# A change to a kernel

A Trainium2 kernel in Tile. Each change is traced through the code before it is run; then its result is given, and at the end why.

## The inputs

From the reference program:

~~~python
D_MODEL = 1024
BATCH = 1
SEQ = 1024
DEPTH = 1
CHUNK = 64
N_LEFT_CHUNKS = 8
HEAD_DIM = 64
N_HEADS_A = 8
N_HEADS_B = 8
WIDTH_A = N_HEADS_A * HEAD_DIM
WIDTH_B = N_HEADS_B * HEAD_DIM
MIX_WIDTH = WIDTH_A + WIDTH_B
MAX_REL = 128
Q_BLOCK = 128
D_FF = 2816
CONV_WIDTH = 3
EPS = 1e-6
NEG_INF = -1e30
kernel_name = "hybrid_chunked_stickbreaking_convffn"
_drawn_inputs = setup_inputs
def setup_inputs(seed: int = 0) -> dict:
    key = jax.random.key(seed)
    ks = jax.random.split(key, 16)
    f32 = jnp.float32
    x = jax.random.normal(ks[0], (BATCH, SEQ, D_MODEL), f32)
    norm1_g = 1.0 + 0.02 * jax.random.normal(ks[1], (DEPTH, D_MODEL), f32)
    w_in = jax.random.normal(ks[2], (DEPTH, D_MODEL, 3 * MIX_WIDTH), f32) * D_MODEL ** -0.5
    rel_bias = 0.1 * jax.random.normal(ks[3], (DEPTH, N_HEADS_A, 2 * MAX_REL + 1), f32)
    norm_a_g = 1.0 + 0.02 * jax.random.normal(ks[4], (DEPTH, WIDTH_A), f32)
    norm_b_g = 1.0 + 0.02 * jax.random.normal(ks[5], (DEPTH, WIDTH_B), f32)
    w_out = jax.random.normal(ks[6], (DEPTH, MIX_WIDTH, D_MODEL), f32) * MIX_WIDTH ** -0.5
    norm2_g = 1.0 + 0.02 * jax.random.normal(ks[7], (DEPTH, D_MODEL), f32)
    w_ffn_in = jax.random.normal(ks[8], (DEPTH, D_MODEL, 2 * D_FF), f32) * D_MODEL ** -0.5
    conv_w = jax.random.normal(ks[9], (DEPTH, CONV_WIDTH, 2 * D_FF), f32) * CONV_WIDTH ** -0.5
    conv_b = 0.01 * jax.random.normal(ks[10], (DEPTH, 2 * D_FF), f32)
    w_ffn_out = jax.random.normal(ks[11], (DEPTH, D_FF, D_MODEL), f32) * D_FF ** -0.5
    final_g = 1.0 + 0.02 * jax.random.normal(ks[12], (D_MODEL,), f32)
    return {"x": x, "norm1_g": norm1_g, "w_in": w_in, "rel_bias": rel_bias,
            "norm_a_g": norm_a_g, "norm_b_g": norm_b_g, "w_out": w_out,
            "norm2_g": norm2_g, "w_ffn_in": w_ffn_in, "conv_w": conv_w,
            "conv_b": conv_b, "w_ffn_out": w_ffn_out, "final_g": final_g}
def setup_inputs(seed=0):
    import zlib
    import numpy as np
    out = dict(_drawn_inputs(seed))
    spreads = {}
    factors = {'norm_a_g': 5.319, 'norm_b_g': 5.129, 'norm2_g': 5.023, 'conv_b': 8.0, 'final_g': 2.887}
    for name, (base, spread) in spreads.items():
        noise = np.random.default_rng([zlib.crc32(name.encode()), seed]).standard_normal(out[name].shape)
        drawn = base * np.exp(spread * noise) if base else spread * noise
        out[name] = __import__('jax').numpy.asarray(drawn.astype(out[name].dtype))
    for name, factor in factors.items():
        out[name] = (out[name] * factor).astype(out[name].dtype)
    return out
~~~

## The kernel

This version passes the check below. Parts that the changes do not touch are left out, as marked.

~~~python
from contextlib import ExitStack, contextmanager
import concourse.bass as bass
import concourse.tile as tile
from concourse import mybir
from concourse._compat import with_exitstack
from concourse.masks import make_identity
F32 = mybir.dt.float32
F32R = mybir.dt.float32r
BF16 = mybir.dt.bfloat16
AF = mybir.ActivationFunctionType
ALU = mybir.AluOpType
AX = mybir.AxisListType
P = 128
T = 1024
D = 1024
KT = 8
G = 2
GW = 512
FF = 2816
NF = FF // P
EPS = 1e-6
NEG = -1e30
K_ORDER = (tuple(range(8)), (0, 4, 1, 5, 2, 6, 3, 7))
RING = 7
POOL_I = (0, 3, 6)
T_SLOTS = {
    "t2": ("s0", "s1", "s2", "s3"), "t3": ("s11", "s6", "h1", "l1"), "t4": ("h2", "l2", "x4", "x5"),
}
CHUNKS = (range(5), range(5, 10))
LAST = ((0, 3), (3, 6), (6, 8))
ORDER_B = (0, 7, 1, 6, 2, 5, 3, 4)
POOLD = (2, 6)
POOLM = (2,)
RATE_B, LEAD_B = 32.0, 8.0
RATES_A, LEAD_A = (25.0, 25.0, 25.0, 25.0), 4.0
DRAIN = 1.6
EARLY = 2
SQ_LAG = 2
WARM = 10
TAIL_A = (6, 8, 4)
X2_TAGS = ("h1", "l1", "h2", "l2", "x4", "x5", "h0", "l0")
H2_TAGS = {0: ("x6", "x7"), 1: ("x0", "x1"), 2: ("x2", "x3")}
C_G1, C_G2, C_GY, C_GF, C_W0, C_W1, C_W2, C_CB, C_TB = 0, 8, 16, 24, 32, 76, 120, 164, 208
C_N = 216
def r32(ap):
    return ap.bitcast(F32)
@with_exitstack
def tile_hybrid_block(
    ctx: ExitStack,
    tc: tile.TileContext,
    xT: bass.AP,
    consts: bass.AP,
    toep: bass.AP,
# ... lines 54 to 59 left out
):
    nc = tc.nc
    V, S, PE, GP = nc.vector, nc.scalar, nc.tensor, nc.gpsimd
    cp = ctx.enter_context(tc.tile_pool(name="cp", bufs=1))
    wp = ctx.enter_context(tc.tile_pool(name="wp", bufs=2))
    ps = ctx.enter_context(tc.tile_pool(name="ps", bufs=2, space=bass.MemoryType.PSUM))
    dp = ctx.enter_context(tc.tile_pool(name="dp", bufs=1, space=bass.MemoryType.DRAM))
    pools = {}
    @contextmanager
    def stage(name):
        with tc.tile_pool(
            name=f"{name}p", bufs=2, space=bass.MemoryType.PSUM, reuse_waits="tile"
        ) as pools["psum"]:
            with tc.tile_pool(name=f"{name}s", bufs=2, reuse_waits="tile") as pools["sbuf"]:
                yield
    def big(name):
        return pools["psum"].tile([P, 2 * GW], F32, tag="big", name=name)
    def zbank(name):
        return pools["psum"].tile([P, GW], F32, tag="z", name=name, bufs=4)
    def med(name):
        return ps.tile([P, GW], F32, tag="med", name=name)
    def pj(name):
        return ps.tile([P, GW], F32, tag="pj", name=name)
    def one(tag, name, dt=F32, shape=(P, T), pool=cp):
        return pool.tile(list(shape), dt, tag=tag, name=name)
    cst = one("cst", "cst", shape=(P, C_N))
    nc.scalar.dma_start(cst, consts)
    def c1(off):
        return cst[:, off : off + 1]
    ident = one("ident", "ident", shape=(P, P))
    make_identity(nc, ident)
    ones = one("ones", "ones", shape=(P, P))
    GP.memset(ones, 1.0)
    first = one("first", "first", BF16)
    GP.memset(first, 0.0)
    GP.tensor_copy(first[:, :P], ident)
    eps = one("eps", "eps", shape=(P, 1))
    GP.memset(eps, EPS)
    def sub(out, a, b, eng=None):
        (eng or V).tensor_tensor(out=out, in0=a, in1=r32(b), op=ALU.subtract)
    def split(hi, lo, src, eng=None):
        S.copy(hi, src)
        sub(lo, src, hi, eng)
    def weights(src, name, pool=wp, tags=("wh", "wl"), eng=None, raw=None, lo_eng=None, bufs=None):
        if raw is None:
            raw = wp.tile([P, D], F32, tag="wr", name=f"{name}_r", bufs=1)
        if src is not None:
            (eng or nc.sync).dma_start(raw, src)
        hi = pool.tile([P, D], F32R, tag=tags[0], name=f"{name}_h", bufs=bufs)
        lo = pool.tile([P, D], F32R, tag=tags[1], name=f"{name}_l", bufs=bufs)
        split(hi, lo, raw, lo_eng)
        return hi, lo
    def rows(g):
        return slice(g * GW, (g + 1) * GW)
    def mm3(outs, wh, wl, sl, mh, ml, first, last, groups=(0, 1)):
        for i, (w, t) in enumerate(((wh, mh), (wh, ml), (wl, mh))):
            for o, g in zip(outs, groups):
                PE.matmul(
                    o, w[:, sl], t[:, rows(g)],
                    start=first and i == 0, stop=last and i == 2,
                )
    def cols(k):
        return slice(k * P, (k + 1) * P)
    def root(r, sums, width):
        S.activation(r, sums, AF.Sqrt, bias=eps, scale=1.0 / width)
        V.reciprocal(r, r)
    def totals(sums, nc_, name):
        o = med(f"{name}_ms")
        for n, s in enumerate(sums):
            for c in range(nc_):
                PE.matmul(
                    o[:, 2 * c : 2 * c + 2], s[:, cols(c)], ones[:, :2],
                    start=n == 0 and c == 0, stop=n == len(sums) - 1, skip_group_check=True,
                )
        return o[:, : 2 * nc_].rearrange("p (c u) -> p c u", u=2)[:, :, 0]
    def rstd(sums, c0, c1, width, rn, name):
        root(rn[:, c0:c1], totals(sums, c1 - c0, name), width)
    def across(ob, rn, c0, c1):
        for c in range(c0, c1):
            PE.transpose(ob[:, cols(c - c0)], rn[:, c : c + 1].to_broadcast([P, P]), ident)
    def spread(rn, c0, c1, rb, name):
        ob = med(f"{name}_rb")[:, : (c1 - c0) * P]
        across(ob, rn, c0, c1)
        S.copy(rb, ob)
    def hpair(k, name, tags=None):
        th, tl = tags or (f"h{k}", f"l{k}")
        return one(th, f"{name}h{k}", F32R), one(tl, f"{name}l{k}", F32R)
    rn1 = one("rn1", "rn1", shape=(P, 8))
    rn2 = one("rn2", "rn2", shape=(P, 8))
    rn3 = one("rn3", "rn3", shape=(P, 8))
    with tc.tile_pool(name="kp", bufs=2) as kp:
        rb1 = kp.tile([P, T], F32, tag="rb", name="rb1", bufs=1)
        def work(tag, name, dt=F32):
            return pools["sbuf"].tile([P, 2 * GW], dt, tag=tag, name=name)
        def half_work(tag, name, dt=F32, bufs=4):
            return pools["sbuf"].tile([P, GW], dt, tag=tag, name=name, bufs=bufs)
        def slot(k, name, dt=F32):
            return one(f"x{k}", name, dt, pool=cp if k < 8 else kp) if k < 8 else kp.tile(
                [P, T], dt, tag=f"x{k}", name=name, bufs=1
            )
# ... lines 160 to 163 left out
        zero = kp.tile([P, 2 * GW], BF16, tag="tmp", name="zero")
# ... lines 165 to 168 left out
        def preload(src, name, tag, pool=wp, tags=("wh", "wl"), bufs=None):
            return weights(src, name, pool, tags, raw=work(tag, f"{name}_r"), bufs=bufs)
        halves = (slice(0, GW), slice(GW, T))
        raw = work("wa", "q0_r")
        pre = {12: (wp.tile([P, D], F32R, tag="wh", name="q0_h"), wp.tile([P, D], F32R, tag="wl", name="q0_l"))}
        t0 = slot(0, "xin0")
        nc.sync.dma_start(raw[:, halves[0]], w_in[12][:, halves[0]])
        nc.sync.dma_start(t0[:, halves[0]], xT[0][:, halves[0]])
        nc.sync.dma_start(t0[:, halves[1]], xT[0][:, halves[1]])
        nc.sync.dma_start(raw[:, halves[1]], w_in[12][:, halves[1]])
        hh, hl, sums, xin = [], [], [], []
        def enter(k, r):
            a, b, t = hh[k][:, r], hl[k][:, r], xin[k][:, r]
            S.activation(a, t, AF.Copy, scale=c1(C_G1 + k))
            V.scalar_tensor_tensor(
                out=b, in0=t, scalar=c1(C_G1 + k), in1=r32(a), op0=ALU.mult, op1=ALU.subtract
            )
        def square(k):
            t = xin[k]
            if k % 2:
                GP.tensor_tensor(out=t, in0=t, in1=t, op=ALU.mult)
            else:
                S.activation(t, t, AF.Square)
            if k < 2:
                sums.append(t)
            else:
                V.tensor_tensor(out=sums[k % 2], in0=sums[k % 2], in1=t, op=ALU.add)
        for k in range(KT):
            xin.append(slot(k, f"xin{k}") if k else t0)
            if k:
                nc.sync.dma_start(xin[k], xT[k])
            a, b = hpair(k, "hT")
            hh.append(a)
# ... lines 202 to 213 left out
        for k in range(KT - SQ_LAG, KT):
            square(k)
        tc.keep_in_program_order(S.preload_act_table_set("sqrt_and_others"))
        pre[0] = preload(w_v[0], "v0_0", "wa", kp, ("y1", "y2"), 1)
        pre[1] = preload(w_v[1], "v0_1", "wb", kp, ("x10", "x11"), 1)
        def project(ct, outs, name):
            wh, wl = weights(w_in[ct], name, lo_eng=GP)
            for g in range(G):
                for k in range(KT):
                    mm3(outs[g : g + 1], wh, wl, cols(k), hh[k], hl[k], k == 0, k == KT - 1, (g,))
                    yield 0.65
        def scaled(o, g, scale, name):
            f = kp.tile([P, GW], F32, tag="tmp", name=f"{name}_f{g}")
            V.scalar_tensor_tensor(
                out=f, in0=o, scalar=scale, in1=rb1[:, rows(g)], op0=ALU.mult, op1=ALU.mult
            )
            return f
        A, B = slice(0, 64), slice(64, 128)
        qk_of, v_of = {}, {}
        def stack_q(n, outs):
            s = 6 * (n % 2)
            qa, qb = slot(s, f"qa{n}", F32R), slot(s + 1, f"qb{n}", F32R)
            for g in range(G):
                f, r = scaled(outs[g], g, 0.125, f"q{n}"), rows(g)
                S.copy(qa[A, r], f[A, :])
                S.copy(qb[B, r], f[B, :])
                sub(qa[B, r], f[A, :], qa[A, r])
                sub(qb[A, r], f[B, :], qb[B, r])
                yield
            qk_of[n] = [qa, qb]
        def stack_k(n, outs):
# ... lines 245 to 247 left out
            for g in range(G):
# ... lines 249 to 252 left out
                    for t, h, l in ((ka, A, la), (kb, B, lb), (ka, B, la), (kb, A, lb)):
                        sub(l[h, r], f[A if t is ka else B, :], t[h, r])
                else:
                    GP.tensor_copy(ka[A, r], f[A, :])
                    GP.tensor_copy(kb[B, r], f[B, :])
                    nc.sync.dma_start(r32(ka[B, r]), r32(ka[A, r]))
                    nc.sync.dma_start(r32(kb[A, r]), r32(kb[B, r]))
                    sub(la[A, r], f[A, :], ka[A, r])
                    sub(lb[B, r], f[B, :], kb[B, r])
                    nc.sync.dma_start(r32(la[B, r]), r32(la[A, r]))
                    nc.sync.dma_start(r32(lb[A, r]), r32(lb[B, r]))
                yield
            qk_of[n] += [ka, kb, la, lb]
        def project_qk(n):
            base, p = (12, n) if n < 4 else (0, n - 4)
            for ct, what, stack in ((base + p, "q", stack_q), (base + 4 + p, "k", stack_k)):
                outs = [pj(f"{what}{n}_p{g}") for g in range(G)]
                wh, wl = weights(w_in[ct], f"{what}{n}", lo_eng=GP)
                st = stack(n, outs)
                steps = [(g, k) for g in range(G) for k in range(KT)]
                if n == 7 and what == "k":
                    steps = [(g, k) for ks in (range(4, 8), range(4)) for g in range(G) for k in ks]
                count, ready = [0] * G, 0
                for i, (g, k) in enumerate(steps):
                    if n == 7 and what == "k" and i in (KT, KT + 4):
                        prepare_b(rbb_of[0], i // 4 - 2)
                    count[g] += 1
                    last = count[g] == KT
                    mm3(outs[g : g + 1], wh, wl, cols(k), hh[k], hl[k], count[g] == 1, last, (g,))
                    yield 0.65
                    ready += last
                    while ready and at["qk"] >= n - 2:
                        next(st)
                        ready -= 1
                while ready:
                    if at["qk"] >= n - 2:
                        next(st)
                        ready -= 1
                    else:
                        yield None
                next(st, None)
        def project_v(n):
            u0 = 2 * (n // 2)
            us = [pre[i] if n == 0 else weights(w_v[u0 + i], f"v{n}_{i}", lo_eng=GP) for i in range(2)]
            for i in range(2):
                v_of[n + i] = kp.tile([P, T], F32, tag="v", name=f"v{n + i}", bufs=4)
            for half_t in range(2):
                os = [pj(f"v{n}_p{half_t}_{i}") for i in range(2)]
                for u, (wh, wl) in enumerate(us):
                    for t4 in range(4):
                        t = 4 * half_t + t4
                        ov = os[t4 // 2][:, (t4 % 2) * 256 : (t4 % 2) * 256 + 256]
                        for k in range(4 * u, 4 * u + 4):
                            sl = slice((k % 4) * 256, (k % 4) * 256 + 256)
                            for i, (a, b) in enumerate(((hh, wh), (hl, wh), (hh, wl))):
                                PE.matmul(
                                    ov, a[k][:, cols(t)], b[:, sl],
                                    start=k == 0 and i == 0 and t4 % 2 == 0,
                                    stop=k == KT - 1 and i == 2, skip_group_check=True,
                                )
                        for tt in (t - 1, t) if u == 1 and t4 % 2 else ():
                            for i in range(2):
                                c = (tt % 2) * 256 + i * P
# ... lines 316 to 320 left out
        HS = (A, B)
        class BlockB:
            def __init__(self, n, i):
                self.n, self.i, self.nk, self.nm = n, i, KT - i, f"b{n}_{i}"
                self.z, self.a, self.at = [None] * 2, [None] * 2, [None] * 2
            def scores(self, h):
                i, nk = self.i, self.nk
                qa, qb, ka, kb, la, lb = qk_of[self.n]
                q, k, l = ((qa, ka, la), (qb, kb, lb))[h]
                z = big(f"z{self.nm}_{h}")
                w = nk * P
                at, parts = {
                    1: (P, ((0, 2 * P, -P),)), 5: (192, ((192, 320, 0), (GW, 320, 320))),
                }.get(nk, (0, ((0, GW, 0), (GW, w - GW, GW)) if nk > 4 else ((0, w, 0),)))
                for o, n, k0 in parts:
                    ks = slice(i * P + k0, i * P + k0 + n)
                    PE.matmul(z[:, o : o + n], q[:, cols(i)], k[:, ks], start=True, stop=False)
                    PE.matmul(z[:, o : o + n], q[:, cols(i)], l[:, ks], start=False, stop=True)
                z = z[:, at : at + w]
                a = b_acts.pop(0)
                b_acts.append(a)
                self.a[h] = a
                S.activation(a[:, 1:w], z[:, 1:], AF.Sigmoid)
                S.activation(z, z, AF.Sigmoid, scale=-1.0)
                V.tensor_tensor_scan(
                    out=z, data0=z, data1=first[:, :w], initial=0.0, op0=ALU.mult, op1=ALU.add
                )
                V.tensor_tensor(out=a[:, 1:w], in0=z[:, : w - 1], in1=a[:, 1:w], op=ALU.mult)
            def turn(self, h):
                at = self.at[h] = pools["sbuf"].tile([P, T], F32, tag="pt", name=f"t{self.nm}_{h}", bufs=3)
                for b0 in range(0, self.nk, 4):
                    tp = med(f"tp{self.nm}_{h}_{b0}")
                    m = min(4, self.nk - b0)
                    for b in range(m):
                        PE.transpose(tp[:, cols(b)], self.a[h][:, cols(b0 + b)], ident)
                    S.copy(at[:, b0 * P : (b0 + m) * P], tp[:, : m * P])
            def output(self):
                i, nk = self.i, self.nk
                v, y = v_of[self.n], yb_of[self.n]
                yy = med(f"y{self.nm}")
                for j in range(nk):
                    for h in range(2):
                        off = (i + j) * P + h * 64
                        PE.matmul(
                            yy[HS[h], :P], v[:, off : off + 64], self.at[h][:, cols(j)],
                            start=j == 0, stop=j == nk - 1,
                        )
                V.tensor_copy(y[:, cols(i)], yy[:, :P])
        def load_bias(p):
            bias = kp.tile([P, 2, 2 * P], F32, tag="eb", name=f"bias{p}")
            nc.sync.dma_start(bias, toep[:, 2 * p : 2 * p + 2, :])
            for h in range(2):
                V.tensor_scalar(
                    out=bias[:, h, :], in0=bias[:, h, :], scalar1=c1(C_TB + 2 * p + h),
                    scalar2=None, op0=ALU.subtract,
                )
                GP.memset(bias[64:128, h, 0:64], NEG)
            return bias
        class BlockA:
            def __init__(self, p, i):
                self.p, self.i, self.n = p, i, p + 4
                self.nk = min(KT - i, 5)
                self.cost = self.nk / 30
                self.pr = [None, None]
            def scores(self, h):
                p, i, nk = self.p, self.i, self.nk
                qa, qb, ka, kb, la, lb = qk_of[self.n]
                q, k, l = ((qa, ka, la), (qb, kb, lb))[h]
                bias, qs, nm = bias_of[p], cols(i), f"a{p}_{i}_{h}"
                s = big(f"s{nm}").rearrange("p (b c) -> p b c", b=2)
                if nk == 5:
                    regions = [(s[:, b, :320], i * P + b * 320, 320) for b in range(2)]
                    full = s[:, :, :320]
                    near = s[:, 0, : 2 * P]
                elif nk == 1:
                    regions = [(s[:, 0, : 2 * P], (i - 1) * P, 2 * P)]
                    full = near = s[:, 0, P : 2 * P]
                else:
                    regions = [(s[:, 0, : nk * P], i * P, nk * P)]
                    full = s[:, 0, : nk * P]
                    near = s[:, 0, : 2 * P]
                for o, k0, kw in regions:
                    PE.matmul(o, q[:, qs], k[:, k0 : k0 + kw], start=True, stop=False)
                    PE.matmul(o, q[:, qs], l[:, k0 : k0 + kw], start=False, stop=True)
                if nk == 5:
                    V.memset(s[0:64, 1, 256:320], NEG)
                bb = bias[:, h, :] if nk > 1 else bias[:, h, :P]
                V.tensor_tensor(out=near, in0=near, in1=bb, op=ALU.add)
                st = kp.tile([P, 4], F32, tag="st", name=f"st{nm}", bufs=4)
                V.tensor_reduce(
                    out=st[:, 0:1], in_=full, axis=AX.XY if nk == 5 else AX.X, op=ALU.max,
                    negate=True,
                )
                pr = pools["sbuf"].tile([P, 5 * P], F32, tag="ws", name=f"p{nm}", bufs=3)
                po = pr[:, : nk * P]
                if nk == 5:
                    po = po.rearrange("p (b c) -> p b c", b=2)
                S.activation(po, full, AF.Exp, bias=st[:, 0:1], accum_out=st[:, 1:2])
                V.reciprocal(st[:, 2:3], st[:, 1:2])
                S.activation(pr[:, : nk * P], pr[:, : nk * P], AF.Copy, scale=st[:, 2:3])
                self.pr[h] = pr
            def turn(self, h):
                nk, nm = self.nk, f"a{self.p}_{self.i}"
                m = min(nk, 4)
                if h == 0:
                    self.pt = pools["sbuf"].tile([P, 10, P], F32, tag="pt", name=f"pt{nm}")
# ... lines 427 to 429 left out
                S.copy(self.pt[:, 4 * h : 4 * h + m, :], tp[:, : m * P])
                if h == 1 and nk == 5:
                    tp = med(f"tp{nm}_2")
                    for b in range(2):
                        PE.transpose(tp[:, cols(b)], self.pr[b][:, cols(4)], ident)
                    S.copy(self.pt[:, 8:, :], tp[:, : 2 * P])
            def output(self):
                p, i, nk = self.p, self.i, self.nk
                v = v_of[self.n]
                if i % 4 == 0:
                    yq_of[p] = kp.tile([P, GW], F32, tag="sq", name=f"yq{p}_{i}", bufs=1)
                yq = yq_of[p]
                yy = med(f"yy{p}_{i}")
                for c in range(nk):
                    for h in range(2):
                        PE.matmul(
                            yy[HS[h], :P],
                            v[:, (i + c) * P + h * 64 : (i + c) * P + (h + 1) * 64],
                            self.pt[:, 4 * h + c if c < 4 else 8 + h, :],
                            start=c == 0, stop=c == nk - 1,
                        )
                V.tensor_copy(yq[:, cols(i % 4)], yy[:, :P])
                if i == 3:
                    yh[p] = kp.tile([P, T], F32R, tag=f"y{p}", name=f"yh{p}", bufs=1)
                    if p < 2:
                        yl[p] = work("wq", f"yl{p}", F32R)
                    else:
                        yl[p] = kp.tile([P, T], F32R, tag="v", name=f"yl{p}", bufs=4)
                if i % 4 == 3:
                    r = rows(i // 4)
                    S.activation(yh[p][:, r], yq, AF.Copy, scale=c1(C_GY + p))
                    V.scalar_tensor_tensor(
                        out=yl[p][:, r], in0=yq, scalar=c1(C_GY + p),
                        in1=r32(yh[p][:, r]), op0=ALU.mult, op1=ALU.subtract,
                    )
        x2, yh, yl, yb_of, yq_of, bias_of = {}, {}, {}, {}, {}, {}
        rbb_of, sq_of = {}, {}
        def gained(i, y, rb, g):
            r = rows(g)
            V.scalar_tensor_tensor(
                out=y, in0=y, scalar=c1(C_GY + i), in1=rb[:, r], op0=ALU.mult, op1=ALU.mult
            )
            split(yh[i][:, r], yl[i][:, r], y)
        def spread_b():
            rbb = kp.tile([P, T], F32, tag="v", name="rbb", bufs=4)
            for g in range(G):
                spread(rn2, 4 * g, 4 * g + 4, rbb[:, rows(g)], f"nb_{g}")
            return rbb
        def prepare_b(rbb, g):
            for i in range(4, 8):
                if g == 0:
                    yh[i], yl[i] = hpair(i, "y")
                y = kp.tile([P, GW], F32, tag="tmp", name=f"yb{i}_{g}")
                nc.sync.dma_start(y, spill[i - 4][:, rows(g)])
                gained(i, y, rbb, g)
        def out_part(wh, wl, base, d, g, name):
            o = pj(f"{name}_{d}_{g}")
            for k in range(base, base + 4):
                off = (k - base) * 256 + (d % 2) * P
                mm3([o], wh, wl, slice(off, off + P), yh[k], yl[k], k == base, k == base + 3, (g,))
                if k < base + 3:
                    yield 0.65
            if base == 0:
                f = kp.tile([P, GW], F32, tag="tmp", name=f"{name}f_{d}_{g}")
                V.tensor_tensor(out=f, in0=o, in1=rba[:, rows(g)], op=ALU.mult)
                o = f
            V.tensor_tensor(out=x2[d][:, rows(g)], in0=x2[d][:, rows(g)], in1=o, op=ALU.add)
            yield 0.65
        def out_b(dps):
            for dp in dps:
                wh, wl = weights(w_out[dp], f"wob{dp}", lo_eng=GP)
                ds = (2 * dp, 2 * dp + 1)
                for d in ds:
                    x2[d] = one(X2_TAGS[d], f"x2_{d}")
                    nc.sync.dma_start(x2[d], xT[d])
                for g in range(G):
                    for d in ds:
                        yield from out_part(wh, wl, 4, d, g, "pb")
        oq, ok = (big(f"{w}0_p") for w in "qk")
        for i in range(KT + 1):
            for o, ct, k in ((oq, 12, i), (ok, 16, i - 1)):
                if 0 <= k < KT:
                    mm3(
                        [o[:, rows(g)] for g in range(G)], *pre[ct], cols(k), hh[k], hl[k],
                        k == 0, k == KT - 1,
                    )
        v0 = project_v(0)
        for i in range(5):
            next(v0)
        for g in range(G):
            rstd([t[:, rows(g)] for t in sums], 4 * g, 4 * g + 4, D, rn1, f"n1_{g}")
        for g in range(G):
            next(v0)
            spread(rn1, 4 * g, 4 * g + 4, rb1[:, rows(g)], f"n1_{g}")
            next(v0)
        tc.keep_in_program_order(S.preload_act_table_set("sigmoid_and_others"))
        for st, o in ((stack_q, oq), (stack_k, ok)):
            for _ in st(0, [o[:, rows(g)] for g in range(G)]):
# ... lines 528 to 531 left out
        def filler():
            yield from v0
            for n in range(1, 8):
                if n % 2 == 0:
                    while at["av"] < n - 3:
                        yield None
                    yield from project_v(n)
                yield from project_qk(n)
            yield from out_b(range(EARLY))
            while at["qk"] < 6:
                yield None
            yield from out_b(range(EARLY, 4))
        fill = filler()
        done = [0.0]
        def run(amount):
            done[0] -= amount
            while done[0] < 0:
                c = next(fill, None)
                if c is None:
                    done[0] = 0.0
                    return
                done[0] += c
        def need(n):
            def missing():
                return len(qk_of.get(n, ())) < 6 or n not in v_of
            while missing():
                c = next(fill)
                if c is not None:
                    done[0] += c
                elif missing():
                    raise RuntimeError("the filler waits for attention that waits for it")
        spill = [dp.tile([P, T], F32, tag=f"s{n}", name=f"spill{n}") for n in range(4)]
        x2_d = [dp.tile([P, T], F32, tag=f"x2{d}", name=f"x2d{d}") for d in range(KT)]
        with stage("b"):
            b_acts = [pools["sbuf"].tile([P, T], F32, tag=f"b{i}", name=f"acts{i}", bufs=1) for i in range(3)]
# ... lines 567 to 570 left out
            run(LEAD_B)
            ending = []
            for b in range(len(items) + 3):
                cur, h = items[b] if b < len(items) else (None, 0)
                step = (RATE_B / 16 if cur else DRAIN) / (1.5 if b < 2 else 3)
                if cur:
                    n = cur.n
                    if n not in yb_of:
                        need(n)
                        yb_of[n] = kp.tile([P, T], F32, tag=f"y{(0, 1, 2, 1)[n]}", name=f"y{n}", bufs=1)
# ... lines 581 to 584 left out
                run(step)
                if ending:
                    o = ending.pop(0)
                    o.output()
                    if o.i == ORDER_B[-1]:
                        n, y = o.n, yb_of[o.n]
                        at["av"] = n
                        nc.sync.dma_start(spill[n], y)
                        for g in range(G):
                            S.activation(y[:, rows(g)], y[:, rows(g)], AF.Square)
# ... lines 595 to 597 left out
                if 0 <= b - 2 < len(items):
                    u, h = items[b - 2]
                    u.turn(h)
                    if h == 1:
                        ending.append(u)
                run(step)
        a_stage = stage("a")
        a_stage.__enter__()
        blocks = [BlockA(p, i) for p in range(4) for i in range(KT)]
        run(LEAD_A)
        def add_last(g):
            a = rn3[:, 4 * g : 4 * g + 4]
            V.tensor_tensor(out=a, in0=a, in1=totals([yq_of[3]], 4, f"na{g}"), op=ALU.add)
        bias_of[0] = load_bias(0)
        for b in range(len(blocks) + 2):
            cur = blocks[b] if b < len(blocks) else None
            turning = blocks[b - 1] if 0 <= b - 1 < len(blocks) else None
            ending = blocks[b - 2] if 0 <= b - 2 < len(blocks) else None
            step = (cur.cost * RATES_A[cur.p] if cur else DRAIN) / 4
            if b == len(blocks):
                at["qk"] = 7
            if cur and cur.i == 0:
                n, p = cur.n, cur.p
                at["qk"] = n - 1
                need(n)
            if b in (2, 3):
                g = b - 2
                V.tensor_copy(
                    rn2[:, 4 * g : 4 * g + 4], totals([yb_of[0][:, rows(g)]], 4, f"nb_{g}")
                )
                if g == 1:
                    root(rn2, rn2, 512)
            if cur and cur.i == 2:
                if cur.p < 3:
                    bias_of[cur.p + 1] = load_bias(cur.p + 1)
                if cur.p == 1:
                    rbb_of[0] = spread_b()
            if cur and cur.p == 3 and cur.i in (3, 4):
                g = cur.i - 3
                V.tensor_copy(
                    rn3[:, 4 * g : 4 * g + 4], totals([sq_of[0][:, rows(g)]], 4, f"na_{g}")
                )
            if ending and ending.p == 3 and ending.i == 4:
                add_last(0)
            for h in range(2):
                if cur:
                    cur.scores(h)
                run(step)
                if ending and h == 0:
                    ending.output()
                    if ending.i == 7:
                        at["av"] = ending.n
                    if ending.i % 4 == 3:
                        p, r = ending.p, rows(ending.i // 4)
                        yq = yq_of[p]
                        if p == 0:
                            if ending.i == 3:
                                sq_of[0] = kp.tile([P, T], F32, tag="y3", name="sq_a", bufs=1)
                            S.activation(sq_of[0][:, r], yq, AF.Square)
                        else:
                            S.activation(yq, yq, AF.Square)
                            if p < 3:
                                GP.tensor_tensor(
                                    out=sq_of[0][:, r], in0=sq_of[0][:, r], in1=yq, op=ALU.add
                                )
                if turning:
                    turning.turn(h)
                run(step)
        for _ in range(TAIL_A[0]):
            next(fill, None)
        add_last(1)
        root(rn3, rn3, 512)
        rba = kp.tile([P, T], F32, tag="rb", name="rba", bufs=1)
        for _ in range(TAIL_A[1]):
            next(fill, None)
        for g in range(G):
            for _ in range(TAIL_A[2]):
                next(fill, None)
            spread(rn3, 4 * g, 4 * g + 4, rba[:, rows(g)], f"na_{g}")
        for _ in fill:
            pass
        def norm_part(d, r, accs, pool, name):
            x2_part(x2, d, r, accs, pool, name)
        def x2_part(x2, d, r, accs, pool, name, sq=None):
            own = KT - len(accs)
            if d == 0 or d > own:
                S.activation(accs[max(d - own, 0)], x2[d][:, r], AF.Square)
            else:
                if sq is None:
                    sq = pool.tile([P, GW], F32, tag="sq", name=f"{name}_sq{d}", bufs=1)
                sq = sq[:, : r.stop - r.start]
                S.activation(sq, x2[d][:, r], AF.Square)
                GP.tensor_tensor(out=accs[0], in0=accs[0], in1=sq, op=ALU.add)
        wa = [
# ... lines 692 to 697 left out
        acc0 = kp.tile([P, 2 * GW], F32, tag="v", name="n2_acc0", bufs=4)
        accs = {0: [acc0[:, rows(i)] for i in range(2)]}
        hp2 = [None] * KT
        def second_norm(g):
# ... lines 702 to 707 left out
            for i, k in enumerate(K_ORDER[g]):
                if g == 0:
                    hp2[k] = hpair(k, "h2", H2_TAGS.get(k))
                f, (h, l) = x2[k][:, r], (t[:, r] for t in hp2[k])
                if low:
                    sub(*low.pop())
# ... lines 714 to 723 left out
        def first_weights(ct):
            up_w[ct] = weights(None, f"up{ct}", raw=up_r[ct])
        for g in range(G):
            if g == 1:
                at1 = wp.tile([P, 2 * GW], F32, tag="wr", name="n2_at1", bufs=1)
                accs[1] = [at1[:, rows(i)] for i in range(2)]
                up_r = {ct: kp.tile([P, D], F32, tag="v", name=f"up{ct}_r", bufs=4) for ct in (0, NF)}
                for ct in (0, NF):
                    nc.sync.dma_start(up_r[ct], w_up[ct])
                loads_order = tc.manual_schedule(engines={nc.sync.engine})
                loads_order.__enter__()
                own_order = tc.manual_schedule(engines={V.engine, S.engine, GP.engine})
                own_order.__enter__()
            for d in range(KT):
                for _ in out_part(*wa[d // 2], 0, d, g, "pa"):
                    pass
                nc.sync.dma_start(x2_d[d][:, rows(g)], x2[d][:, rows(g)])
                norm_part(d, rows(g), accs[g], kp, f"n2_{g}")
                for _ in range((0, (1, 1, 1, 1, 1, 1, 1, 2)[d])[g]):
                    next(norms[0])
                if g == 1 and d == 4:
                    first_weights(0)
        first_weights(NF)
        a_stage.__exit__(None, None, None)
    with stage("ffn"):
        fp = pools["sbuf"]
        lo, hi = halves
        def at(slot, name, dt=F32):
            pool = wp if slot == "wr" else fp if slot[0] == "s" else cp
            return pool.tile([P, T], dt, tag=slot, name=name, bufs=1)
        def minus(out, a, b, eng):
            eng.tensor_tensor(out=out, in0=a, in1=b, op=ALU.subtract)
        def plus(out, a, b, eng):
            eng.tensor_tensor(out=out, in0=a, in1=b, op=ALU.add)
        def piece(src, name, eng=None):
            h, l = [fp.tile([P, GW], F32R, tag=t, name=f"{name}{t}", bufs=RING) for t in ("ph", "pl")]
            split(h, l, src, eng)
            return h, l
        act_d = [dp.tile([P, T], F32, tag=f"a{f}", name=f"act{f}") for f in range(NF)]
        tt, up_p, up_raw = {}, {}, {}
        scratch = [at(f"s{12 + i}", f"scr{i}") for i in range(2)]
        RAWS = (("s4", "s5"), ("wr", "h0"))
        def load_up(f):
            up_raw[f] = [at(t, f"up{ct}_r") for t, ct in zip(RAWS[f % 2], (f, NF + f))]
            for t, ct in zip(up_raw[f], (f, NF + f)):
                nc.sync.dma_start(t, w_up[ct])
        class Left:
            def __init__(self, f):
                self.f = f
                self.g, self.v = up_raw.pop(f)
                self.p = up_p[f] = {}
                self.src = {
                    "a11": self.g[:, lo], "a12": self.g[:, hi], "s1": self.v[:, lo], "s2": self.g[:, lo],
                    "s3": self.g[:, lo], "s4": self.g[:, hi], "a22": self.v[:, hi],
                }
            def whole_high(self):
                self.w = [wp.tile([P, D], F32R, tag=t, name=f"up{self.f}{t}") for t in ("wh", "wl")]
                S.copy(self.w[0], self.g)
            def whole_low(self):
                wh, wl = self.w
                sub(wl, self.g, wh)
                self.p["a11"], self.p["a12"] = (wh[:, lo], wl[:, lo]), (wh[:, hi], wl[:, hi])
            def make(self, what, eng=None):
                g, v = self.g, self.v
                if what == "s1":
                    plus(v[:, lo], v[:, lo], v[:, hi], eng or V)
                elif what == "s2":
                    minus(g[:, lo], v[:, lo], g[:, lo], eng or V)
                elif what == "s4":
                    minus(g[:, hi], g[:, hi], g[:, lo], eng or V)
                else:
                    minus(g[:, lo], v[:, hi], g[:, lo], eng or V)
            def high(self, what):
                h, l = [
                    fp.tile([P, GW], F32R, tag=t, name=f"u{what}_{self.f}{t}", bufs=RING)
                    for t in ("ph", "pl")
                ]
                self.p[what] = h, l
                S.copy(h, self.src[what])
            def low(self, what, eng=None):
                h, l = self.p[what]
                sub(l, self.src[what], h, eng)
        def raw_t1(k):
            return scratch[k // 2][:, halves[k % 2]]
        def combine(what, k):
            a, b, t1 = x2[k], x2[k + 4], raw_t1(k)
            if what == "t2":
                minus(t1, a[:, hi], a[:, lo], V)
                minus(a[:, hi], b[:, hi], a[:, hi], V)
                minus(b[:, hi], b[:, hi], t1, V)
            src = {"t2": b[:, hi], "t3": a[:, hi], "t4": b[:, lo]}[what]
            t = tt[what, k] = at(T_SLOTS[what][k], f"{what}_{k}", F32R)
            S.copy(t[:, lo], src)
            return lambda: sub(t[:, hi], src, t[:, lo])
        def combine_all(what):
            low = None
            for k in range(4 if what == "t4" else 0):
                minus(x2[k + 4][:, lo], x2[k + 4][:, lo], x2[k + 4][:, hi], V)
            for k in range(4):
                nxt = combine(what, k)
                if low:
                    low()
                low = nxt
            low()
        def right(what, k):
            if (what, k) in tt:
                t = tt[what, k]
                return t[:, lo], t[:, hi]
            pair, r = {
                "b11": (hp2[k], lo), "t1": (hp2[k], hi), "b21": (hp2[k + 4], lo),
                "b22": (hp2[k + 4], hi),
            }[what]
            return pair[0][:, r], pair[1][:, r]
        def product(o, f, left, what, start=True):
            wh, wl = up_p[f].pop(left)
            for k in range(4):
                bh, bl = right(what, k)
                for i, (w, t) in enumerate(((wh, bh), (wh, bl), (wl, bh))):
                    PE.matmul(
                        o, w[:, cols(k)], t, start=start and k == 0 and i == 0,
                        stop=k == 3 and i == 2, skip_group_check=True,
                    )
        class Finish:
            def __init__(self, f, cg, cv):
                self.f, self.c, self.t = f, {"g": cg, "v": cv}, {}
            def ct(self, w):
                return self.f if w == "g" else NF + self.f
            def first(self, w):
                slot = "s9" if w == "g" else ("s10", "l0")[self.f % 2]
                ct, t = self.ct(w), at(slot, f"{w}t{self.f}")
                self.t[w] = t
                S.activation(t, self.c[w], AF.Identity, bias=c1(C_CB + ct), scale=c1(C_W2 + ct))
            def taps(self, w):
                ct, o, t = self.ct(w), self.c[w], self.t[w]
                for lag, c in ((1, C_W1), (2, C_W0)):
                    V.scalar_tensor_tensor(
                        out=t[:, : T - lag], in0=o[:, lag:], scalar=c1(c + ct),
                        in1=t[:, : T - lag], op0=ALU.mult, op1=ALU.add,
                    )
            def silu(self):
                S.activation(self.t["g"], self.t["g"], AF.Silu)
            def gate(self):
                V.tensor_tensor(out=self.t["v"], in0=self.t["v"], in1=self.t["g"], op=ALU.mult)
                nc.sync.dma_start(act_d[self.f], self.t["v"])
        def up_first():
            o = {(g, ct): zbank(f"u{ct}_{g}") for g in range(G) for ct in (0, NF)}
            c = {f: (at("s7", f"cg{f}"), at("s8", f"cv{f}")) for f in (0,)}
            raws = [at(t, f"up1_r{i}") for i, t in enumerate(("s9", "s10"))]
            for t, ct in zip(raws, (1, NF + 1)):
                nc.sync.dma_start(t, w_up[ct])
            load_up(2)
            w1 = [[], []]
            def weights1(n):
                w1[n] += [piece(raws[n][:, r], f"up1_{n}{i}") for i, r in enumerate(halves)]
            def plain(o, w, k, g, first, last, r=None):
                wh, wl = w
                for i, (a, t) in enumerate(((wh, 0), (wh, 1), (wl, 0))):
                    PE.matmul(
                        o, a[:, cols(k if r is None else r)], hp2[k][t][:, rows(g)],
                        start=first and i == 0, stop=last and i == 2,
                    )
            n = 0
# ... lines 886 to 902 left out
            def weights2(n):
                h, l = [wp.tile([P, D], F32R, tag=t, name=f"up2_{n}{t}") for t in ("wh", "wl")]
                S.copy(h, raws2[n])
                w2.append((h, l))
                return lambda: sub(l, raws2[n], h)
            def product_1(n, bank):
                os = [bank(f"u1_{n}{g}") for g in range(G)]
                for k in range(KT):
                    for g in range(G):
                        plain(os[g], w1[n][k // 4], k, g, k == 0, k == KT - 1, k % 4)
                for g in range(G):
                    S.copy(c[1][n][:, rows(g)], os[g])
# ... lines 915 to 970 left out
        def up_second(done, left):
            f = 3
            a, x = (zbank(f"u3_{n}") for n in ("a", "x"))
            p1 = fp.tile([P, GW], F32, tag="eb", name="p1_3", bufs=1)
# ... lines 975 to 1021 left out
        def up_pair(f, done, left, after):
# ... lines 1023 to 1026 left out
            p1 = fp.tile([P, GW], F32, tag="eb", name=f"p1_{f}", bufs=1)
# ... lines 1028 to 1081 left out
        def load_down(p, what, slot):
            f = 2 * p + what // 2
            t = at(slot, f"dr{p}_{what}")
            nc.sync.dma_start(t, act_d[f] if what % 2 else w_dn[f])
            dn_raw[p, what], where[p, what] = t, slot
        def high(src, name):
            n = n_piece[0] % (RING + 4)
            n_piece[0] += 1
            if n < RING:
                h, l = [fp.tile([P, GW], F32R, tag=t, name=f"{name}{t}", bufs=RING) for t in ("ph", "pl")]
            else:
                if (n - RING) % 2 == 0:
                    halves_of[0] = [
                        wp.tile([P, D], F32R, tag=t, name=f"{name}{t}") for t in ("wh", "wl")
# ... lines 1096 to 1133 left out
        def banks(which):
            n = len(bank)
            if which:
                return [med(f"dm{n}_{i}") for i in range(2)] + [pj(f"dj{n}_{i}") for i in range(2)]
            return [zbank(f"dz{n}_{i}") for i in range(4)]
        def collect(c, i, o, m):
            if i in (0, 5):
                u = u2n[m // 2][:, halves[m % 2]]
                if (c, i) == (0, 0):
                    S.copy(u, o[m])
                else:
                    plus(u, u, o[m], V)
            else:
                x, r = {1: (4, hi), 2: (0, lo), 3: (0, hi), 4: (4, hi), 6: (4, lo)}[i]
                plus(x2n[x + m][:, r], x2n[x + m][:, r], o[m], V)
        def spread_u2(d, r, m):
            u = u2n[m // 2][:, halves[m % 2]]
            plus(x2n[d + m][:, r], x2n[d + m][:, r], u, V)
        entries = [(c, i, p) for c, ps_ in enumerate(CHUNKS) for i in range(7) for p in ps_]
        ready = iter([(i, p) for _, i, p in entries])
        steps = {}
        def step_down():
            e = next(ready, None)
            now = prepare_down(e) if e else None
            if now:
                next(now)
            if "low" in steps:
                next(steps.pop("low"))
            if now:
                steps["low"] = now
        late = [
            lambda: done.taps("v"), lambda: done.taps("g"), lambda: done.silu(), lambda: done.gate()
# ... lines 1166 to 1168 left out
        def freed(i, p):
            if p < 5:
                free = {5: (1, 0), 6: (3, 2)}.get(i, ())
                if i == 6 and p:
                    return
                for n in free:
                    if waiting:
                        load_down(*waiting.pop(0), where[p, n])
            elif i == 5 and p in (5, 6):
                f = 2 * NP + p - 5
                last_x[f] = [at(where[p, n], f"lx{f}_{n}", F32R) for n in (1, 0)]
                late.append(lambda f=f: split(*last_x[f], last_raw[f][1]))
        NP = 10
        last_w, last_x, last_raw = {}, {}, {}
        def load_last():
            for n, f in enumerate((2 * NP, 2 * NP + 1)):
                last_raw[f] = [at(where[1 + n, k], f"lr{f}_{k}") for k in (2, 3)]
                for t, src in zip(last_raw[f], (w_dn[f], act_d[f])):
                    nc.sync.dma_start(t, src)
                last_w[f] = [at(where[3 + n, k], f"lw{f}_{k}", F32R) for k in (2, 3)]
                late.append(lambda f=f: split(*last_w[f], last_raw[f][0]))
        def last_down(chunk, x2):
# ... lines 1191 to 1197 left out
            def final(c0, c_end):
# ... lines 1199 to 1204 left out
                rb = fp.tile([P, GW], F32, tag="eb", name=f"n3_{c0}_rbs", bufs=1)[:, :n]
                S.copy(rb, ob)
                pool_d = POOLD if c_end == KT else POOLM
                for d in sorted(range(KT), key=lambda d: d not in pool_d):
                    x = x2[d][:, sl]
                    y = res[d // 4][:, d % 4, :] if c_end == KT else x
                    if d in pool_d:
# ... lines 1212 to 1216 left out
                    if c_end < KT:
                        nc.sync.dma_start(outT[d][:, sl], y)
                    if d not in pool_d:
                        yield
            def go(steps):
                for _ in range(steps):
                    while todo and next(todo[0], 1):
                        todo.pop(0)
            todo = []
            for c0, c_end in LAST:
                sl = slice(c0 * P, c_end * P)
                for d in range(KT):
                    o = (med if d % 2 else pj)(f"dnl_{d}_{c0}")[:, : (c_end - c0) * P]
                    for n, f in enumerate(chunk):
                        (wh, wl), (xh, xl) = last_w[f], last_x[f]
                        for i, (w, t) in enumerate(((wh, xh), (wh, xl), (wl, xh))):
                            PE.matmul(
                                o, w[:, cols(d)], t[:, sl], start=n == 0 and i == 0,
                                stop=n == len(chunk) - 1 and i == 2,
                            )
# ... lines 1237 to 1254 left out
                def after(n):
                    pass
# ... lines 1257 to 1327 left out
    def a(name):
        return np.asarray(inputs[name])
    def cols(v):
        return v.reshape(-1, P).T
    def tiles(w):
        k, n = w.shape
        return w.reshape(k // P, P, n // P, P).transpose(2, 1, 0, 3).reshape(n // P, P, k)
# ... lines 1335 to 1359 left out
def kernel(**inputs):
# ... lines 1361 to 1365 left out
    for name, v in _layout(inputs).items():
        v = _np.ascontiguousarray(v)
        arrays[f"in_{name}_dram"] = v
        args.append(
            nc.dram_tensor(f"in_{name}_dram", v.shape, mybir.dt.from_np(v.dtype), kind="ExternalInput").ap()
        )
    out = nc.dram_tensor("out_0_dram", (KT, P, T), F32, kind="ExternalOutput").ap()
# ... lines 1373 to 1377 left out
~~~

## The check

Each version is built for the chip and then run in the instruction-level simulator with its race detector on. The run must end, and the outputs must be finite and agree with the reference within bounds. A version can fail by a data race, a semaphore race, a deadlock, NaN or inf, wrong values, a read of memory that it has not written, or a refusal by the build. The simulator fills memory that was never written with NaN and refuses most reads of bytes that still belong to an earlier tile. Tile gives a tile its slot at its first write; tiles of one tag take their slots in the order in which the code first writes them, while other ready work may be reordered; a deadlock over slots is found when the kernel is built.

## Change 1, to the kernel above

~~~diff
--- before.py
+++ after.py
@@ -271,11 +271,12 @@
                 st = stack(n, outs)
                 steps = [(g, k) for g in range(G) for k in range(KT)]
                 if n == 7 and what == "k":
-                    steps = [(g, k) for ks in (range(4, 8), range(4)) for g in range(G) for k in ks]
+                    steps = [(g, k) for ks in ((1, 4, 5, 6, 7), (0, 2, 3)) for g in range(G) for k in ks]
                 count, ready = [0] * G, 0
                 for i, (g, k) in enumerate(steps):
-                    if n == 7 and what == "k" and i in (KT, KT + 4):
-                        prepare_b(rbb_of[0], i // 4 - 2)
+                    if n == 7 and what == "k" and i in (10, 13):
+                        prepare_b(rbb_of[0], i // 13)
+                        load_x2(i // 13)
                     count[g] += 1
                     last = count[g] == KT
                     mm3(outs[g : g + 1], wh, wl, cols(k), hh[k], hl[k], count[g] == 1, last, (g,))
@@ -495,13 +496,16 @@
                 o = f
             V.tensor_tensor(out=x2[d][:, rows(g)], in0=x2[d][:, rows(g)], in1=o, op=ALU.add)
             yield 0.65
+        def load_x2(d):
+            x2[d] = one(X2_TAGS[d], f"x2_{d}")
+            nc.sync.dma_start(x2[d], xT[d])
         def out_b(dps):
             for dp in dps:
                 wh, wl = weights(w_out[dp], f"wob{dp}", lo_eng=GP)
                 ds = (2 * dp, 2 * dp + 1)
                 for d in ds:
-                    x2[d] = one(X2_TAGS[d], f"x2_{d}")
-                    nc.sync.dma_start(x2[d], xT[d])
+                    if d not in x2:
+                        load_x2(d)
                 for g in range(G):
                     for d in ds:
                         yield from out_part(wh, wl, 4, d, g, "pb")
@@ -637,13 +641,13 @@
                 V.tensor_copy(
                     rn3[:, 4 * g : 4 * g + 4], totals([sq_of[0][:, rows(g)]], 4, f"na_{g}")
                 )
-            if ending and ending.p == 3 and ending.i == 4:
-                add_last(0)
             for h in range(2):
                 if cur:
                     cur.scores(h)
                 run(step)
                 if ending and h == 0:
+                    if ending.p == 3 and ending.i == 4:
+                        add_last(0)
                     ending.output()
                     if ending.i == 7:
                         at["av"] = ending.n
@@ -666,6 +670,7 @@
         for _ in range(TAIL_A[0]):
             next(fill, None)
         add_last(1)
+        tc.keep_in_program_order(S.preload_act_table_set("sqrt_and_others"))
         root(rn3, rn3, 512)
         rba = kp.tile([P, T], F32, tag="rb", name="rba", bufs=1)
         for _ in range(TAIL_A[1]):
~~~

### Trace

1. The diff, hunk by hunk.
- Hunk 1: the `steps` order of the n=7 `k` projection changes to k in (1,4,5,6,7), then (0,2,3). `prepare_b` moves from i=8,12 to i=10,13, and `load_x2(i // 13)` is added. Touched: `hh`/`hl` tags h0..h7 and l0..l7, two `pj` banks, `tmp`, and the sync queue.
- Hunk 2: `load_x2` is split out of `out_b`, guarded by `if d not in x2`. Tags `X2_TAGS[d]`.
- Hunk 3: `add_last(0)` moves from before the `h` loop into `h == 0`, after `cur.scores(0)` and `run(step)`. Touched: `yq_of[3]` (tag `sq`, bufs=1), `med`, `rn3[:, 0:4]`.
- Hunk 4: a pinned `preload_act_table_set("sqrt_and_others")` goes before `root(rn3, rn3, 512)`.

2. Steps by hand. The list has 16 entries. i=0..4 are g0 with k=1,4,5,6,7, and i=5..9 are g1 with the same k. i=10,11,12 are g0 with k=0,2,3, and i=13,14,15 are g1 with k=0,2,3. Every (g, k) pair appears once. `count[0]` is 1 at i=0, 5 at i=4 and 8 at i=12; `count[1]` is 1 at i=5 and 8 at i=15. So `start` is raised only on the first matmul of each group and `stop` only on the last.

3. Do the two open accumulations clear each other? The Trainium skill's PSUM page says that a first matmul clears the written-bits of the whole 2 KiB bank. `outs = [pj(...) for g in range(G)]` gives two tiles of [128, 512] fp32, which is 2048 bytes and one bank each. At i=5 the start for g1 falls in the other bank, so g0's five partial terms stand. At i=10 g0 continues with start false onto set bits. Only the order of the sum changes.

4. Is `prepare_b` given the right halves? 10 // 13 = 0 and 13 // 13 = 1, so g=0 creates `yh[i], yl[i] = hpair(i, "y")` and g=1 fills the second half. The tiles take h4..h7 and l4..l7. The old occupants `hh[4..7]`, `hl[4..7]` are read in this projection at i=1..4 and i=6..9, all traced before i=10. The later steps read only k=0,2,3. The q projection of n=7 and `project_v(6)` come earlier in `filler`, and nothing after `project_qk(7)` reads `hh`. The occupants can therefore be released.

5. `load_x2(0)` at i=10 writes tag `h1`, and `load_x2(1)` at i=13 writes tag `l1`. Could `hh[1]` or `hl[1]` still be needed? k=1 is read at i=0 (g0) and i=5 (g1) and in no later step. This is why k=1 was moved into the first part. Had the old order stayed, k=1 would have been read after i=10 and the load would wait on matmuls behind it; with the new order both tags are free of later readers. Tile orders the DMA's write after those matmuls.

6. Can the sync queue lock up? Its order is now the weights of `k7`, four `yb` loads from `spill`, x2_0, four more `yb` loads, x2_1, then `w_out[0]`. x2_0 waits for matmuls i=0 and i=5 and earlier projections, whose weights were loaded ahead of it. The `yb` loads take `tmp` in turn, each freed by `gained`, which needs `rbb`, `yh`, `yl` and V and ACT work traced earlier or beside it. x2_1 waits on the same PE steps. No wait points at an item behind it on the queue.

7. The `tmp` order: g0's sum ends at i=12, so its `scaled` may run there, and `prepare_b(1)` follows at i=13. The earlier text had the end at i=11 and the call at i=12, so the sequence of first writes is the same. If `at["qk"] < 5`, `ready` keeps 1 and the scaling comes later; `f` is a short-lived tile in either order. The lines of `stack_k` are partly left out; its printed slots are not touched by the new loads, since h1 and l1 are not slots that `slot(k)` gives.

8. Is `rbb_of[0]` present? It is set at `cur.p == 1`, `cur.i == 2`. The first use moves from i=8 to i=10, hence later in the filler, with the same total of yields. That can only move the read away from the assignment.

9. `out_b` with dp=0: ds=(0,1). Both keys are in `x2`, so neither is reloaded, and the tiles hold `xT[0]` and `xT[1]` in full. For dp=1 the keys 2 and 3 are absent and `load_x2` runs as the old two lines did, on h2 and l2. `x2` and `load_x2` are both defined before `fill = filler()`, so the closure finds them. The first consumer is `out_part`, whose add reads and writes `x2[d]` after the DMA; Tile tracks that.

10. `add_last(0)`: which bytes does `yq_of[3]` hold? At ending (3,3) the line `S.activation(yq, yq, AF.Square)` squares blocks 0..3 in place, after `yh`/`yl` were taken in `output`. In the next trip, ending is (3,4); `cur` is (3,6). `cur.scores(0)` and `run(step)` do not touch `sq` or `rn3`. Then `add_last(0)` stands before `ending.output()`, where `if i % 4 == 0` makes a new `yq` and rebinds `yq_of[3]`. A placement after it would sum the wrong tile; here the old tile is still bound. The new tile's first write waits for the totals' matmuls, traced before.

11. `rn3[:, 0:4]` is first written at cur (3,3) from `sq_of[0]`, three trips before. So the add reads written bytes, once, since the condition sits under `h == 0`. `add_last(1)` still comes after the loop, with blocks 4..7 squared at ending (3,7). The `med` tile of the totals is used by PE, then read by V; two `med` slots in code order do not block. V reads a single PSUM tensor there, which the Trainium skill's PSUM page allows.

12. The table load: the ScalarE page says that a function missing from the active set gives garbage, and that the back end puts a load before activations that need one. All `Exp` work is traced before the loop ends, and the next special function is `Sqrt` in `root`. The copies of the tail are filler functions in every set. The pin follows traced work and depends on none later; the same call already stands after the first norm's squares.

13. Weighing: no finding remains. The riskiest new access is the x2_0 load into h1 in the middle of the projection, closed by `((1, 4, 5, 6, 7), (0, 2, 3))`, which puts both reads of k=1 at i=0 and i=5, before i=10. The second is the moved `add_last(0)`, closed by its place ahead of `ending.output()`. The forecast is that the version passes; what doubt is left lies in scheduling with the pinned load and in the left-out lines.

Verdict before the run: it passes the check (chance of passing: 88 in 100).

### Result

The version passed the check.

## Why change 1 passed

A near version read memory that it had not written, or went out of bounds:

~~~text
RuntimeError: Attempt to read data for sbuf tensor yq3_4_5529 (id: 479) accessed memory that's potentially conflicting with
  - yq3_0_5217 (line 441, id: 446)
~~~

From that version to this one:

~~~diff
--- before.py
+++ after.py
@@ -642,6 +642,4 @@
                     rn3[:, 4 * g : 4 * g + 4], totals([sq_of[0][:, rows(g)]], 4, f"na_{g}")
                 )
-            if ending and ending.p == 3 and ending.i == 5:
-                add_last(0)
             for h in range(2):
                 if cur:
@@ -649,4 +647,6 @@
                 run(step)
                 if ending and h == 0:
+                    if ending.p == 3 and ending.i == 4:
+                        add_last(0)
                     ending.output()
                     if ending.i == 7:
~~~

The easiest place to break is `add_last(0)`. It sums `totals([yq_of[3]], 4, ...)` over all four 128-column blocks of whatever tile `yq_of[3]` names at that moment. `output()` rebinds that name when `i % 4 == 0`, to a new tile in the same `sq` tag with `bufs=1`, and then fills only `yq[:, cols(i % 4)]`. Blocks 0 to 3 are squared in place when `ending.i` is 3. In the trip with `ending.i == 4`, `add_last(0)` now stands ahead of `ending.output()`, so it still sees the full old tile.

The near version called it at `ending.i == 5`, before the `h` loop. The `output()` of block 4 had then rebound the name, and only columns 0 to 127 of `yq3_4` were written. The sum also read columns 128 to 511, which still held `yq3_0`. The message names exactly this pair, `yq3_4_5529` and `yq3_0_5217`. The rule that decides comes from the code (rebinding) and from the checker's refusal to read an earlier tile's bytes. The kernel before the change was safe because its call, also at `ending.i == 4`, stood before the loop.

On a chip. No chip run of this version is shown, and a pass in the simulator leaves that open.

The trace in hindsight. The forecast was right. Step 10 decided it: it named the rebinding at `if i % 4 == 0` and saw that a call after it "would sum the wrong tile", the near version's fault. Step 5's recount holds too: k=1 is read at i=0 and i=5, before the load at i=10. The pass settles for the simulator the doubts about the pinned table load and the slot order. Steps 6 and 7 rested partly on left-out lines: `stack_k` also issues copies on `nc.sync` in its `else` branch, whose condition is not printed, and step 6's queue order omits them.

To carry over. When a read of a tile through a rebindable name is moved across loop trips, find the line that rebinds the name and check that the read comes before it if the old tile is meant, or after every block of the new tile is written if the new one is meant.
